# A change to a kernel

A Trainium2 kernel in raw Bass. Each change is traced through the code before it is run; then its result is given, and at the end why.

## The inputs

From the reference program:

~~~python
D_MODEL = 1024
BATCH = 1
SEQ = 512
DEPTH = 1
DEC_BATCH = 8
DEC_SEQ = 1
PAST_LEN = 4096
PAGE_SIZE = 128
MIX_WIDTH = D_MODEL
POOL_WIDTH = MIX_WIDTH // 2
POOL_GROUPS = 4
POOL_GROUP_DIM = POOL_WIDTH // POOL_GROUPS
POOL_WINDOWS = (2, 4, 8, 16)
POOL_BUF = max(POOL_WINDOWS) - 1
MLSTM_WIDTH = MIX_WIDTH - POOL_WIDTH
MLSTM_HEADS = 4
MLSTM_HEAD_DIM = MLSTM_WIDTH // MLSTM_HEADS
MLSTM_CHUNK = 64
N_MEM = 256
CA_HEADS = 4
CA_HEAD_DIM = D_MODEL // CA_HEADS
N_GROUPS = 4
EXPERTS_PER_GROUP = 4
N_EXPERTS = N_GROUPS * EXPERTS_PER_GROUP
TOP_K = 2
D_EXPERT = D_MODEL // 4
ALPHA = (2 * DEPTH) ** 0.25
BETA = (8 * DEPTH) ** -0.25
LN_EPS = 1e-5
GATE_OFF = POOL_WIDTH + 4 * MLSTM_WIDTH
IN_COLS = GATE_OFF + 2 * MLSTM_HEADS
kernel_name = "hymba_pool_mlstm_memxattn_hmoe_step"
F32 = jnp.float32
~~~

The reference program's inputs, by name, type and shape:

~~~text
x_prompt: float32 [1, 512, 1024]
x_sample: float32 [8, 1, 1024]
mem_prompt: float32 [1, 256, 1024]
cache_pool: float32 [1, 8, 15, 512]
state_mlstm_C: float32 [1, 8, 4, 128, 128]
state_mlstm_n: float32 [1, 8, 4, 128]
state_mlstm_m: float32 [1, 8, 4]
cache_mem_k: float32 [1, 8, 256, 4, 256]
cache_mem_v: float32 [1, 8, 256, 4, 256]
emb_ln_g: float32 [1024]
emb_ln_b: float32 [1024]
w_in: float32 [1, 1024, 2568]
b_i: float32 [1, 4]
b_f: float32 [1, 4]
pool_w: float32 [1, 4, 128, 128]
pool_scale: float32 [1, 512]
mlstm_norm_g: float32 [1, 512]
w_out: float32 [1, 1024, 1024]
ln1_g: float32 [1, 1024]
ln1_b: float32 [1, 1024]
ca_wq: float32 [1, 1024, 1024]
ca_wk: float32 [1, 1024, 1024]
ca_wv: float32 [1, 1024, 1024]
ca_wo: float32 [1, 1024, 1024]
ln2_g: float32 [1, 1024]
ln2_b: float32 [1, 1024]
w_gr: float32 [1, 1024, 4]
b_gr: float32 [1, 4]
w_er: float32 [1, 1024, 16]
b_er: float32 [1, 16]
w_gate: float32 [1, 16, 1024, 256]
w_up: float32 [1, 16, 1024, 256]
w_down: float32 [1, 16, 256, 1024]
ln3_g: float32 [1, 1024]
ln3_b: float32 [1, 1024]
~~~

## The kernel

This version passes the check below. Parts that the changes do not touch are left out, as marked.

~~~python
import numpy as np
import concourse.bass as bass
from concourse import mybir
from contextlib import ExitStack
F32 = mybir.dt.float32
BF16 = mybir.dt.bfloat16
U32 = mybir.dt.uint32
I32 = mybir.dt.int32
ALU = mybir.AluOpType
ACT = mybir.ActivationFunctionType
AX = mybir.AxisListType.X
D = 1024
NP_, NS = 512, 8
NTOK = NP_ + NS
NT = 5
TR = NTOK // NT
LAST = NP_ - (NT - 1) * TR
KC = D // 128
H, HD = 4, 128
PW = 512
NPOOL = 15
NM = 256
CE = 256
NE, NG, EG = 16, 4, 4
# ... lines 25 to 30 stand in the diff
LW = 3
ALPHA = 2.0 ** 0.25
LN_EPS = 1e-5
GRP = [(0, 3 * TR), (3 * TR, 2 * TR)]
COLS = 316
PADC = 16
# ... lines 37 to 49 left out
def layer_kernel(nc, a, o):
    (o_xp, o_xs, o_ppool, o_pC, o_pn, o_pm, o_pmk, o_pmv, o_spool, o_sC, o_sn, o_sm) = o
    ctx = ExitStack()
    with ctx:
        def sb(name, shape, dt=F32):
            return ctx.enter_context(nc.sbuf_tensor(name, shape, dt))
        def sem(name):
            return ctx.enter_context(nc.semaphore(name))
        def dram(name, shape, dt=F32):
            return nc.dram_tensor(name, shape, dt, kind="Internal").ap()
        qk_d = dram("qk_d", [NS, 1024])
        swc_d = dram("swc_d", [NS, H])
        sq2_d = dram("sq2_d", [NS, D])
        x2_d = dram("x2_d", [NTOK, D])
        lst_d = dram("lst_d", [NE * R, LW], U32)
        acc_d = dram("acc_d", [NTOK + R, D])
        lst_e = lst_d.rearrange("(r e) w -> r e w", e=NE)
        xn = sb("xn", [128, NT, D])
        xT = sb("xT", [128, KC, NTOK])
        wring = sb("wring", [128, WR, KC, 512])
        con = sb("con", [128, COLS])
        gb = sb("gb", [128, 2, D])
        mkT = sb("mkT", [128, KC, NM])
        mv = sb("mv", [128, 2, D])
        poolw = sb("poolw", [128, 4, 128])
# ... lines 75 to 98 left out
        uw = PADC + NTOK
# ... lines 100 to 108 left out
        earlier = lambda b: BUF[:b].count(BUF[b])
# ... lines 110 to 113 left out
        tokz = view(15854, LW * NE * R // 128, "p (j e w) -> p j e w", e=NE, w=LW)
# ... lines 115 to 123 left out
        paT = view(10464, 4160, "p (h m c) -> p h m c", h=4, m=2)
        Er = view(14830, 1024, "p (s m) -> p s m", s=4)
        qb = xT.rearrange("p k c -> p (k c)")[:, 0:4 * D].rearrange("p (s d) -> p s d", d=D)
        paz = view(14830, 2048, "p (m r c) -> p m r c", m=2, r=32)
        ctxT = mixT
        dnr = view(0, 6144, "p (s f d) -> p s f d", s=3, f=2)
# ... lines 130 to 152 left out
        lists = smp[0:C, 1056:1056 + LW * NE].rearrange("p (e w) -> p e w", w=LW)
        list1 = smp[0:C, 1106:1106 + LW]
        gate3 = smp[0:C, 1110:1113]
# ... lines 156 to 160 left out
        act_full, act_free, dve_full, dve_free = sem("act_full"), sem("act_free"), sem("dve_full"), sem("dve_free")
# ... lines 162 to 166 left out
        blk_in = [sem(f"blk_in{i}") for i in range(WR)]
# ... lines 168 to 184 left out
        sq2_out, kq_done = sem("sq2_out"), sem("kq_done")
        qb_in = [sem(f"qb_in{i}") for i in range(4)]
# ... lines 187 to 193 left out
        xg_in = [sem(f"xg_in{i}") for i in range(3)]
        dn_in = [sem(f"dn_in{i}") for i in range(3)]
# ... lines 196 to 198 left out
        y_out = [sem(f"y_out{i}") for i in range(3)]
# ... lines 200 to 203 left out
        xa_ready, tok_ready, gate_set = sem("xa_ready"), sem("tok_ready"), sem("gate_set")
# ... lines 205 to 207 left out
        at, used = {}, {}
# ... lines 209 to 221 left out
        gate_w = a["w_gate"][0].rearrange("e (p k) f -> p e k f", p=128)
        up_w = a["w_up"][0].rearrange("e (p k) f -> p e k f", p=128)
        gu_ring = wring.rearrange("p s k c -> p s (k c)").rearrange("p s (g k f) -> p s g k f", g=2, k=KC)
        down_w = a["w_down"][0].rearrange("e (f p) d -> p e f d", p=128)
        one_expert = lambda w, e: w[:, bass.ds(e, 1)].rearrange("p one k f -> p (one k) f")
# ... lines 227 to 237 left out
        def _(pe):
            na, nd = [0], [0]
            def bank_a():
                k = na[0]
                na[0] += 1
                if k >= 3:
                    pe.wait_ge(act_free, k - 2)
                return RING_A[k % 3]
            def bank_d():
                k = nd[0]
                nd[0] += 1
                if k >= 3:
                    pe.wait_ge(dve_free, k - 2)
                return RING_D[k % 3]
# ... lines 252 to 352 left out
            def scores(h):
# ... lines 354 to 364 left out
                last.then_inc(dve_full, 1)
                bk = bank_d()
                nc.tensor.transpose(bk[0:LAST, 0:128], kT[:, h, 4 * TR:NP_], ident).then_inc(dve_full, 1)
                at["keys", h] = nd[0]
            def numerators(h):
                for j in range(NT):
# ... lines 371 to 377 left out
                    last.then_inc(act_full, 1)
                at["numerators", h] = na[0]
            def state(h):
                pe.wait_ge(dve_free, at["keys", h])
# ... lines 382 to 388 left out
                last.then_inc(dve_full, 1)
                at["state", h] = nd[0]
            def transpose_heads(h, bk=None):
# ... lines 392 to 396 left out
                last.then_inc(dve_full, 1)
                at.setdefault(("heads", h), nd[0])
            def transpose_last(i):
# ... lines 400 to 403 left out
                last.then_inc(dve_full, 1)
# ... lines 405 to 431 left out
            for g in range(4):
                pe.wait_ge(dif_done, g + 1)
                for c0, cn in GRP:
                    bk = bank_a()
                    mm(bk[:, 0:cn], poolw[:, g, :], uT[:, g, PADC + c0:PADC + c0 + cn], start=True, stop=True).then_inc(act_full, 1)
            at["pool"] = na[0]
            def rows_project(t, names, src):
                for name in names:
                    w = use_block(name)
                    bk = bank_d()
                    contract(bk[0:TR, :], lambda k: src[:, k, t * TR:t * TR + TR], lambda k: w[:, k, :]).then_inc(dve_full, 1)
                    used[BI[name]] = (dve_full, nd[0])
            WO = ("wo0", "wo1")
            pe.wait_ge(act_free, na[0])
            pe.wait_ge(dve_free, nd[0])
# ... lines 447 to 456 left out
            pe.wait_ge(dve_free, at["heads", 3])
            for name, bk in zip(WO, banks):
                w = wring[:, BI[name] % WR]
                mm(bk[0:TR, :], mixT[:, KC - 1, 0:TR], w[:, KC - 1, :], start=False, stop=True).then_inc(dve_full, 1)
# ... lines 461 to 463 left out
            bk = bank_d()
            for h in range(H):
                last = nc.tensor.transpose(bk[0:NS, h * 128:h * 128 + 128], cq[:, h, :], ident)
            last.then_inc(dve_full, 1)
# ... lines 468 to 470 left out
            bk = bank_d()
            for h in range(H):
                last = nc.tensor.transpose(bk[:, h * NS:h * NS + NS], vsn[:, h * 128:h * 128 + 128], ident[0:NS, 0:NS])
            last.then_inc(dve_full, 1)
            samples_mixed = nd[0]
            rows_project(3, WO, mixT)
            transpose_x(2, x1_ready)
            pe.wait_ge(dve_free, samples_mixed)
# ... lines 479 to 482 left out
            pe.wait_ge(act_free, na[0])
            project("wq0", range(4), groups=GRP[1:2])
            project("wq1", range(4), groups=GRP[1:2])
            pe.wait_ge(act_free, na[0])
            for q in range(2):
                bk = bank_a()
                for k in range(4):
                    last = nc.tensor.transpose(bk[0:NS, k * 128:k * 128 + 128], qcT[:, 4 * q + k, NP_:NTOK], ident)
                last.then_inc(act_full, 1)
            at["sample q"] = na[0]
            project("wq1", range(4), groups=GRP[0:1])
            pe.wait_ge(act_free, na[0])
            NQ = NT * 4
            def attend(n):
                t, h = divmod(n, 4)
                bk = bank_a()
                for k in range(2):
                    last = mm(bk[0:TR, 0:NM], qcT[:, 2 * h + k, t * TR:t * TR + TR], mkT[:, 2 * h + k, :], start=(k == 0), stop=(k == 1))
                last.then_inc(act_full, 1)
# ... lines 502 to 512 stand in the diff
                for m in range(2):
                    last = mm(bk[:, 0:cn], mv[:, m, h * CE + ec * 128:h * CE + ec * 128 + 128], paT[:, h, m, c0:c0 + cn], start=(m == 0), stop=(m == 1))
                last.then_inc(act_full, 1)
            for n in range(NQ):
                attend(n)
# ... lines 518 to 530 stand in the diff
            def transpose_sample_scores():
                pe.wait_ge(k_used, NS)
                bk = bank_d()
                for m in range(2):
                    last = nc.tensor.transpose(bk[0:32, m * 128:m * 128 + 128], sS[:, m, :], ident)
                last.then_inc(dve_full, 1)
                at["sample scores"] = nd[0]
            def transpose_sample_probs():
                pe.wait_ge(s_prob, 1)
                bk = bank_d()
                for m in range(2):
                    last = nc.tensor.transpose(bk[:, m * 32:m * 32 + 32], Es[:, m * 128:m * 128 + 128], ident[0:32, 0:32])
                last.then_inc(dve_full, 1)
                at["sample probs"] = nd[0]
            CTX = MBANK[0]
            def sample_context(samples):
                pe.wait_ge(dve_free, at["sample probs"])
# ... lines 548 to 555 left out
            def transpose_context():
                pe.wait_ge(ctx_copied, 1)
                bk = bank_a()
                for ec in range(2):
                    last = nc.tensor.transpose(bk[:, ec * 256:ec * 256 + 128], ctxs[:, ec * 128:ec * 128 + 128], ident)
                last.then_inc(act_full, 1)
                at["sample context"] = na[0]
            def router(t):
                bk = bank_a()
                contract(bk[0:20, 0:TR], lambda k: wr[:, k, :], lambda k: xT[:, k, t * TR:t * TR + TR]).then_inc(act_full, 1)
                at["router", t] = na[0]
            def router_rows(t):
                pe.wait_ge(act_free, at["router", t])
                bk = bank_d()
                nc.tensor.transpose(bk[0:TR, 0:20], lgT[:, t % 2, :], ident[0:20, 0:20]).then_inc(dve_full, 1)
                at["router rows", t] = nd[0]
            def count_choices(n):
                a0, a1 = ROUTED[n]
                pe.wait_ge(mask_ready, n + 1)
                bk = bank_d()
                for t in range(a0, a1 + (a1 == NT)):
                    for i in range(min(t + 1, NT)):
                        last = mm(bk[0:TR, t * NE:t * NE + NE], (trib if i == t else onesb)[:, :], Mb16[:, i, :],
                                  start=(i == 0), stop=(i == min(t, NT - 1)))
                last.then_inc(dve_full, 1)
# ... lines 581 to 608 left out
            pe.wait_ge(act_free, na[0])
# ... lines 610 to 613 left out
            pe.wait_ge(dve_free, nd[0])
            GU = [ps[2], ps[3], ps[6]]
            YB = [ps[4], ps[5]]
            def turn_rows(e, s, k):
# ... lines 618 to 620 left out
                pe.wait_ge(xg_in[s], k * 16 + 16)
# ... lines 622 to 626 left out
            def gate_up(e, s, k):
                pe.wait_ge(blk_in[s], k * 32 + (16 * (NB // WR) + 32))
# ... lines 629 to 634 left out
            def down(e, s, k, first=False):
                pe.wait_ge(dn_in[s], k * 16 + 16)
# ... lines 637 to 657 left out
            with pe.Fori(1, 4) as i:
# ... lines 659 to 667 left out
            with pe.If(over > 0):
                with pe.Fori(0, NE) as e:
                    pe.wait_ge(ov_w, e * 48 + 48)
                    for c in range(1, NCH):
# ... lines 672 to 679 left out
                        for f in range(4):
                            last = contract(GU[0][:, f * C:f * C + C], lambda kk: gu_ring[:, 0, f // 2, kk, f % 2 * 128:f % 2 * 128 + 128],
# ... lines 682 to 684 left out
                        for q in range(2):
                            for f in range(2):
                                last = mm(YB[q][:, :], hh[:, 0, f, :], dnr[:, 0, f, q * 512:q * 512 + 512], start=(f == 0), stop=(f == 1))
                        last.then_inc(ov_y, 1)
        @block.sync
        def _(sp):
            def block_load(i):
                if i >= WR:
                    sp.wait_ge(*used[i - WR])
                sp.dma_start(wring[:, i % WR], BLOCKS[i][1]).then_inc(blk_in[i % WR], 16)
            def kv_load(n):
                if n >= 3:
                    if n - 3 < NS:
                        sp.wait_ge(k_used, n - 2)
                    else:
# ... lines 700 to 709 stand in the diff
                sp.dma_start(wring[:, 0, 2 * q:2 * q + 2, :], BLOCKS[0][1][:, 2 * q:2 * q + 2, :]).then_inc(wk_in[q] if q < 3 else blk_in[0], 16)
            block_load(1)
            xp = a["x_prompt"][0]
            for t in range(NT):
                sp.dma_start(xn[0:rows_of(t), t, :], xp[t * TR:t * TR + rows_of(t), :]).then_inc(x_in, 16)
            sp.dma_start(xn[LAST:TR, NT - 1, :], a["x_sample"][:, 0, :]).then_inc(x_in, 16)
            sp.dma_start(gb[:, 0, :], a["emb_ln_g"].partition_broadcast(128)).then_inc(emb_in, 16)
            sp.dma_start(gb[:, 1, :], a["emb_ln_b"].partition_broadcast(128)).then_inc(emb_in, 16)
            block_load(2)
            sp.dma_start(cache, a["cache_pool"][0].rearrange("b r c -> (b r) c")).then_inc(cache_in, 16)
            for i in range(3, BI["wc0"] + 1):
                block_load(i)
            sp.wait_ge(act_full, at["pool"])
            for n in range(3):
                kv_load(n)
# ... lines 725 to 736 stand in the diff
            expert_load(0, 0)
            for n in range(NS + 3, 2 * NS):
                kv_load(n)
            sp.wait_ge(v_used, NS)
            for e in range(3):
                down_load(e, e)
            for e in (1, 2):
                sp.wait_ge(*used[NB - WR + e])
                expert_load(e, e)
            def refill(e, s):
                sp.wait_ge(gu_full, e - 2)
# ... lines 748 to 757 stand in the diff
                sp.wait_ge(gu_full, NE)
                sp.wait_ge(lst_out, 16 * 2 * NT)
                sp.wait_ge(y_full, NE)
                with sp.Fori(0, NE) as e:
                    sp.wait_ge(ov_go, e * (NCH - 1) + 1)
                    sp.dma_start(gu_ring[:, 0, 0], one_expert(gate_w, e)).then_inc(ov_w, 16)
                    sp.dma_start(gu_ring[:, 0, 1], one_expert(up_w, e)).then_inc(ov_w, 16)
                    sp.dma_start(dnr[:, 0], one_expert(down_w, e)).then_inc(ov_w, 16)
                    for c in range(1, NCH):
# ... lines 767 to 770 left out
                        sp.dma_start(list1.bitcast(U32).unsqueeze(1), lst_e[c * C:c * C + C, bass.ds(e, 1), :]).then_inc(ov_idx, 16)
                sp.wait_ge(ov_go, NE * (NCH - 1) + 1)
            for s in range(3):
                sp.wait_ge(y_out[s], 16 * (6 if s == 0 else 5))
            for t in range(NT):
                sp.dma_start(xn[0:TR, t, :], acc_d[t * TR:t * TR + TR, :]).then_inc(x3_in[t], 16)
# ... lines 777 to 791 left out
        def _(act):
            nf = [0]
            steps = [0]
            A = nc.scalar.activation
            def full():
                k = nf[0]
                nf[0] += 1
                act.wait_ge(act_full, k + 1)
                return RING_A[k % 3]
# ... lines 801 to 805 left out
            for m in range(2):
                for q in range(2):
                    bk = full()
                    A(memT[:, 4 * q:4 * q + 4, m * 128:m * 128 + 128], bk[:, :].rearrange("p (k c) -> p k c", k=4), ACT.Copy).then_inc(act_free, 1)
            for name, dstn in (("k", mkn), ("v", mv)):
                for hf in range(2):
                    for m in range(2):
                        bk = full()
                        A(dstn[:, m, hf * 512:hf * 512 + 512], bk[:, :], ACT.Copy).then_inc(act_free, 1)
                        act.wait_ge(act_free, nf[0])
                        out = (o_pmk if name == "k" else o_pmv)[0, 0].rearrange("(m p) h e -> p m (h e)", p=128)
                        act.dma_start(out[:, m, hf * 512:hf * 512 + 512], dstn[:, m, hf * 512:hf * 512 + 512]).then_inc(mk_out if name == "k" else mv_out, 16)
            for m in range(2):
                for q in range(2):
                    bk = full()
                    A(mkT[:, 4 * q:4 * q + 4, m * 128:m * 128 + 128], bk[:, :].rearrange("p (k c) -> p k c", k=4), ACT.Copy).then_inc(act_free, 1)
            def take_x(t):
                for q in range(2):
                    bk = full()
                    A(xT[:, 4 * q:4 * q + 4, t * TR:t * TR + TR], bk[:, 0:4 * TR].rearrange("p (k c) -> p k c", k=4), ACT.Copy).then_inc(act_free, 1)
# ... lines 826 to 829 left out
            for c0, cn in GRP:
                bk = full()
                A(irow[:, c0:c0 + cn], bk[0:4, 0:cn], ACT.Identity, bias=colv[0:4, 8:9])
                A(frow[:, c0:c0 + cn], bk[32:36, 0:cn], ACT.Identity, bias=colv[32:36, 9:10]).then_inc(act_free, 1)
            act.wait_ge(act_free, nf[0])
            link(A(trow, frow, ACT.Abs))
            link(A(trow, trow, ACT.Exp, scale=-1.0))
            A(trow, trow, ACT.Ln, bias=1.0).then_inc(rows_act, 1)
            def take_projection(dstn, cts, scale, groups=GRP, off=0):
                for ct in cts:
                    for c0, cn in groups:
                        bk = full()
                        A(dstn[:, ct, off + c0:off + c0 + cn], bk[:, 0:cn], ACT.Copy, scale=scale).then_inc(act_free, 1)
            take_projection(qT, range(4), HD ** -0.5)
            act.wait_ge(rows_dve, 1)
            A(trow[:, 0:NP_], trow[:, 0:NP_], ACT.Exp, scale=-1.0).then_inc(rows_act, 1)
# ... lines 846 to 849 left out
            def weights(h):
                act.wait_ge(mb_full, h + 1)
                mb = MBANK[h % 2]
                act.wait_ge(dve_free, at["gcol"])
# ... lines 854 to 859 left out
            def take_numerators(h):
                if h >= 2:
                    act.wait_ge(dve_full, at["heads", h - 2])
                for j in range(NT):
                    bk = full()
                    r = rows_of(j)
                    A(hn[0:r, h % 2, j, :], bk[0:r, 0:HD + 1], ACT.Copy).then_inc(act_free, 1)
            def take_og(cts):
                for ct in cts:
                    for c0, cn in GRP:
                        bk = full()
                        A(sgT[:, ct, c0:c0 + cn], bk[:, 0:cn], ACT.Exp, scale=-1.0).then_inc(act_free, 1)
            def finish_og(cts):
                act.wait_ge(act_free, nf[0])
                x = sgT[:, cts[0]:cts[1] + 1, :]
                link(A(x, x, ACT.Ln, bias=1.0))
                A(x, x, ACT.Exp, scale=-1.0).then_inc(sig_done, 1)
            weights(0)
            act.wait_ge(sgate_dif, 1)
            A(sg8[:, 12:20], sg8[:, 12:20], ACT.Exp)
            A(sg8[:, 20:24], sg8[:, 8:12], ACT.Exp, scale=-1.0).then_inc(sgate_exp, 1)
# ... lines 881 to 894 left out
            for g in range(4):
                for c0, cn in GRP:
                    bk = full()
                    A(mixT[:, g, c0:c0 + cn], bk[:, 0:cn], ACT.Copy, scale=colv[:, g:g + 1]).then_inc(act_free, 1)
# ... lines 899 to 907 left out
            for q in range(2):
                bk = full()
                A(qs2[:, q * 512:q * 512 + 512], bk[0:NS, :], ACT.Copy).then_inc(act_free, 1)
            take_queries(1, GRP[0:1])
            def take_context(h, ec, group, samples):
                c0, cn = group
# ... lines 914 to 923 stand in the diff
                A(Er[0:TR, s, :], Er[0:TR, s, :], ACT.Copy, scale=mx4[0:TR, 8 + s:9 + s]).then_inc(prob_ready, 1)
            NQ = NT * 4
            act.wait_ge(c_store[1], 16 * BUF.count(1))
            for n in range(NQ):
                bk = full()
                act.wait_ge(nmax_done, n + 1)
# ... lines 930 to 943 stand in the diff
            A(Es, RING_D[(at["sample scores"] - 1) % 3][0:32, 0:NM], ACT.Exp, bias=mx4[0:32, 0:1], accum_out=mx4[0:32, 4:5]).then_inc(s_exp, 1)
            def take_router(t):
                bk = full()
                if t >= 2:
                    act.wait_ge(dve_full, at["router rows", t - 2])
                A(lgT[:, t % 2, :], bk[0:20, 0:TR], ACT.Identity, bias=colv[0:20, 10:11]).then_inc(act_free, 1)
            def route_exp(n):
                r = rt[:, ROUTED[n][0]:ROUTED[n][1], :]
                for i, x in enumerate((r[:, :, 20:24], r[:, :, 93:94])):
                    act.wait_ge(rt_dve, 2 * n + i + 1)
                    A(x, x, ACT.Exp).then_inc(rt_act, 1)
            def take_sample_context():
                bk = full()
                assert nf[0] == at["sample context"]
                for ec in range(2):
                    src = bk[:, ec * 256:ec * 256 + 132].rearrange("p (h r) -> p h r", h=4)[:, :, 0:32:4]
                    last = A(ctxT.rearrange("p (h e) c -> p h e c", e=2)[:, :, ec, NP_:NTOK], src, ACT.Copy)
                last.then_inc(act_free, 1)
            def turn_x(t):
                act.wait_ge(x2_ready, t + 1)
                A(xturn[0:TR, t], xn[0:TR, t, :].rearrange("p (q k) -> p k q", k=KC), ACT.Copy).then_inc(x2_turned, 1)
                act.wait_ge(x2_turned, t + 1)
                act.dma_start(x2_d[t * TR:t * TR + TR, :], xturn[0:TR, t].rearrange("p k q -> p (k q)")).then_inc(x2_out, 16)
            act.wait_ge(kq_done, NS)
            for t in range(NT):
# ... lines 969 to 971 left out
                if t == NT - 3:
                    act.wait_ge(v_used, NS)
                    act.wait_ge(sn_out, 16)
                    A(ctxs, MBANK[0][:, 0:CE], ACT.Copy).then_inc(ctx_copied, 1)
# ... lines 976 to 978 left out
                elif t == NT - 1:
# ... lines 980 to 989 left out
            def expert_in(e, s):
                act.wait_ge(xgT_full, e * 2 + 1)
                A(xgT[:, s, 0:4, :], ps[0][:, :].rearrange("p (k c) -> p k c", k=4), ACT.Copy).then_inc(xgT_act, 1)
            def expert_exp(e, s):
# ... lines 994 to 996 left out
                A(sgm[:, 0, :], GU[s][:, 0:2 * C], ACT.Exp, scale=-1.0).then_inc(sgm_ready, 1)
            def expert_out(e, s, k):
                act.wait_ge(y_full, e + 1)
                if not (isinstance(k, int) and k == 0):
                    act.wait_ge(y_out[s], k * 16)
                act.wait_ge(gate_set, e + 1)
                A(ysb[:, s, 0:512], ps[4][:, :], ACT.Copy, scale=gate3[:, s:s + 1]).then_inc(y_act, 1)
# ... lines 1004 to 1006 left out
            for t in range(NT):
                A(xn[0:TR, t, :], xn[0:TR, t, :], ACT.Copy, scale=ALPHA).then_inc(xa_ready, 1)
                act.wait_ge(xa_ready, t + 1)
                act.dma_start(acc_d[t * TR:t * TR + TR, :], xn[0:TR, t, :]).then_inc(acc_out, 16)
# ... lines 1011 to 1029 left out
            with act.If(over > 0):
                act.wait_ge(y_out[0], 96)
                with act.Fori(0, NE * (NCH - 1)) as n:
                    act.wait_ge(ov_gu, n + 1)
                    A(sgm[:, 0, :], GU[0][:, 0:2 * C], ACT.Exp, scale=-1.0).then_inc(ov_sg, 1)
            for t in range(NT):
                act.wait_ge(x3_var, t + 1)
                r = rstd[0:TR, t:t + 1]
                A(r, agg3[0:TR, t, 1:2], ACT.Sqrt, bias=eps[0:TR, :]).then_inc(x3_root, 1)
                if t < NT - 1:
                    act.wait_ge(x3_rstd, t + 1)
                    act.wait_ge(x3_centred, t + 1)
                    A(xn[0:TR, t, :], xn[0:TR, t, :], ACT.Copy, scale=r).then_inc(x3_scaled, 1)
        @block.vector
        def _(dve):
            V = nc.vector
            nf = [0]
            steps = [0]
            def full():
                k = nf[0]
                nf[0] += 1
                dve.wait_ge(dve_full, k + 1)
                return RING_D[k % 3]
# ... lines 1053 to 1083 left out
            last.then_inc(dve_free, 1)
# ... lines 1085 to 1157 left out
            def take_state(h):
# ... lines 1159 to 1162 left out
                V.tensor_copy(Cout[0:1, h % 2, HD:2 * HD], bk[0:1, HD:2 * HD]).then_inc(dve_free, 1)
# ... lines 1164 to 1186 left out
            def take_heads(h):
                bk = full()
                dve.wait_ge(sig_done, h // 2 + 1)
                V.scalar_tensor_tensor(mixT[:, 4 + h, 0:NP_], bk[:, :], colv[:, 4 + h:5 + h], sgT[:, h, 0:NP_], ALU.mult, ALU.mult).then_inc(dve_free, 1)
# ... lines 1191 to 1196 left out
            def take_last(i):
                bk = full()
                V.tensor_copy(un[0:NPOOL + NS, 256 * i:256 * i + 256], bk[0:NPOOL + NS, 0:256]).then_inc(dve_free, 1)
# ... lines 1200 to 1246 left out
            def take_logits(t):
                bk = full()
                V.tensor_copy(rt[:, t, 0:20], bk[0:TR, 0:20]).then_inc(dve_free, 1)
            def residual(t, signal, between=()):
                for q in range(2):
# ... lines 1252 to 1254 left out
                    bk = full()
                    x = xn[0:TR, t, q * 512:q * 512 + 512]
                    V.scalar_tensor_tensor(x, x, ALPHA, bk[0:TR, :], ALU.mult, ALU.add).then_inc(dve_free, 1)
                    dve.wait_ge(dve_free, nf[0])
# ... lines 1259 to 1265 left out
            bk = full()
            ck = P[0:NS, 10964:10964 + 512]
            link(V.tensor_tensor(v4(ck), v4(bk[0:NS, :]), b4(sg8[:, 16:20]), ALU.mult))
            V.tensor_tensor(vsn, vsn, ck, ALU.add).then_inc(dve_free, 1)
            dve.wait_ge(dve_free, nf[0])
# ... lines 1271 to 1284 left out
            bk = full()
            for h in range(H):
                last = V.scalar_tensor_tensor(mixT[:, 4 + h, NP_:NTOK], bk[:, h * NS:h * NS + NS], colv[:, 4 + h:5 + h], sgT[:, h, NP_:NTOK], ALU.mult, ALU.mult)
            last.then_inc(dve_free, 1)
            residual(3, x1_ready)
            residual(4, x1_ready)
            NQ = NT * 4
            def finish_probs(n):
                dve.wait_ge(act_free, at["attend", n])
                s = n % 4
                V.reciprocal(mx4[0:TR, 8 + s:9 + s], mx4[0:TR, 4 + s:5 + s]).then_inc(inv_done, 1)
# ... lines 1296 to 1313 stand in the diff
                V.tensor_reduce(mx4[0:32, 0:1], bk[0:32, 0:NM], AX, ALU.max, negate=True).then_inc(s_nmax, 1)
                dve.wait_ge(s_exp, 1)
                V.reciprocal(mx4[0:32, 8:9], mx4[0:32, 4:5]).then_inc(dve_free, 1)
                dve.wait_ge(dve_free, nf[0])
                V.tensor_scalar(Es, Es, mx4[0:32, 8:9], None, ALU.mult).then_inc(s_prob, 1)
            def take_sample_probs():
                bk = full()
# ... lines 1321 to 1324 left out
                last.then_inc(dve_free, 1)
# ... lines 1326 to 1330 left out
            def choose(n):
# ... lines 1332 to 1334 left out
                O1, O2, tmp = [r[:, :, lo:lo + 16].rearrange("p t (g j) -> p t g j", g=NG) for lo in (40, 56, 72)]
                sc4 = lambda x: x.broadcast_to([TR, T, 4])
                by_group = lambda x: x.unsqueeze(3).broadcast_to([TR, T, NG, EG])
                by_expert = lambda x: x.unsqueeze(2).broadcast_to([TR, T, NG, EG])
# ... lines 1339 to 1347 left out
                link(V.tensor_tensor(tmp, e16.rearrange("p t (g j) -> p t g j", g=NG), by_group(og), ALU.mult))
# ... lines 1349 to 1370 left out
            def list_rows(n):
# ... lines 1372 to 1374 left out
                base = con[0:TR, 296:312].unsqueeze(1).broadcast_to([TR, T, NE])
# ... lines 1376 to 1379 left out
                last.then_inc(dve_free, 1)
                dve.wait_ge(dve_free, nf[0])
# ... lines 1382 to 1386 left out
            def choose_now(n):
                dve.wait_ge(dve_free, nf[0])
# ... lines 1389 to 1423 left out
            def expert_out(e, s, k):
                dve.wait_ge(y_full, e + 1)
                if not (isinstance(k, int) and k == 0):
                    dve.wait_ge(y_out[s], k * 16)
                dve.wait_ge(gate_set, e + 1)
                V.tensor_scalar(ysb[:, s, 512:D], ps[5][:, :], gate3[:, s:s + 1], None, ALU.mult).then_inc(y_dve, 1)
# ... lines 1430 to 1450 left out
            with dve.If(over > 0):
                dve.wait_ge(y_out[0], 96)
                with dve.Fori(0, NE * (NCH - 1)) as n:
# ... lines 1454 to 1467 left out
                    V.tensor_scalar(ysb[:, 0, 512:D], ps[5][:, :], list1[:, 1:2], None, ALU.mult).then_inc(ov_yc, 1)
# ... lines 1469 to 1484 left out
        def _(pool):
            G = nc.gpsimd
# ... lines 1487 to 1491 left out
            link(G.memset(half[:, :], -0.5))
            G.memset(eps[:, :], LN_EPS)
            G.memset(onesb[:, :], 1.0)
            link(G.memset(wg[:, :, :], 0.0))
# ... lines 1496 to 1506 left out
            def norm_rstd():
# ... lines 1508 to 1510 left out
                link(G.tensor_scalar(x, agg[0:TR, 1:2], LN_EPS, None, ALU.add))
                G.tensor_tensor(x, x, half[0:TR, 0:1], ALU.pow).then_inc(rstd_ready, 1)
# ... lines 1513 to 1520 left out
            for t in range(1, NT):
                norm_rstd()
            G.memset(uT[:, :, 0:PADC], 0.0)
            G.memset(pp[:, :, 0:PADC], 0.0)
            G.memset(hn[:, :, :, :], 1.0)
            G.memset(gcol[:, :], 1.0)
            G.memset(vn[:, :, :, HD:HD + 1], 1.0)
            G.memset(tokz[:, :, :, 0:2], 0.0)
            G.iota(tokz[:, :, :, 2].bitcast(I32), pattern=[[1, R // 128], [0, NE]], base=NTOK, channel_multiplier=R // 128).then_inc(memset_done, 1)
            pool.wait_ge(memset_done, 1)
            pool.dma_start(lst_d.rearrange("(p r) w -> p (r w)", p=128), tokz.bitcast(U32).rearrange("p j e w -> p (j e w)")).then_inc(lst_zero, 16)
            def masks(h):
                offs = [0]
                for t in range(NT):
                    offs.append(offs[-1] + NP_ - t * TR)
                for t in range(NT):
                    pool.wait_ge(dve_free, at["scores", h, t])
                    r = rows_of(t)
                    blk = pst[0:r, offs[t]:offs[t] + r]
                    G.affine_select(blk, blk, pattern=[[1, r]], compare_op=ALU.is_ge, fill=0.0, base=0, channel_multiplier=-1).then_inc(sel_done, 1)
            def head_rstd(h, n, m):
                pool.wait_ge(hs_var, h + 1)
                link(G.tensor_scalar(den[0:n, 1, 0:m], hagg[0:n, 0:m, 1:2].rearrange("p t c -> p (t c)"), LN_EPS, None, ALU.add))
                G.tensor_tensor(den[0:n, 1, 0:m], den[0:n, 1, 0:m], half[0:n, 0:m], ALU.pow).then_inc(hs_rstd, 1)
            def state_out(h):
                pool.wait_ge(dve_free, at["state", h])
                pool.dma_start(o_pC[0, 0, h], Cout[:, h % 2, 0:HD]).then_inc(c_out[h % 2], 16)
                pool.dma_start(o_pn[0, 0, h:h + 1], Cout[0:1, h % 2, HD:2 * HD]).then_inc(c_out[h % 2], 16)
            def load_state(b):
# ... lines 1550 to 1553 left out
                pool.dma_start(qk_b[i], qk_d[b].partition_broadcast(128)).then_inc(c_in[i], 16)
            def update_state(b):
# ... lines 1556 to 1559 left out
                G.tensor_tensor(c, c, wv, ALU.mult)
                link(G.tensor_tensor(k, k, vv, ALU.mult))
                G.tensor_tensor(c, c, k, ALU.add).then_inc(cupd_done, 1)
                pool.wait_ge(cupd_done, b + 1)
                pool.dma_start(o_sC[0, b].rearrange("h v k -> v h k"), c).then_inc(c_store[BUF[b]], 16)
            def window_sums(g):
# ... lines 1566 to 1568 left out
                add_windows(G.tensor_tensor, g, link).then_inc(usum_done, 1)
# ... lines 1570 to 1579 left out
            pool.dma_start(wcb[:, :, :].rearrange("p b h -> p (b h)"), swc_d.rearrange("b h -> (b h)").partition_broadcast(128)).then_inc(bounce, 16)
# ... lines 1581 to 1603 left out
            def norm_vectors(gname, bname):
                pool.dma_start(gb[:, 0, :], a[gname][0].partition_broadcast(128)).then_inc(gb_in, 16)
                pool.dma_start(gb[:, 1, :], a[bname][0].partition_broadcast(128)).then_inc(gb_in, 16)
# ... lines 1607 to 1610 left out
            pool.wait_ge(dve_free, at["last u", 1])
# ... lines 1612 to 1622 left out
            pool.dma_start(o_xp[0, 0:(NT - 1) * TR, :], a["ln3_b"][0].partition_broadcast((NT - 1) * TR)).then_inc(beta_out, 16)
            pool.wait_ge(act_free, at["sample q"])
            pool.dma_start(sq2_d, qs2).then_inc(sq2_out, 16)
            for b in range(NS):
                pool.wait_ge(kv_in[b % 3], 16 * (b // 3 + 1))
                pool.wait_ge(qb_in[b % 4], 16 * (b // 4 + 1))
# ... lines 1629 to 1635 stand in the diff
            pool.wait_ge(tok_ready, 2)
            def scatter_lists(n):
                pool.wait_ge(dst_ready, n + 1)
                for t in range(*ROUTED[n]):
                    for k in range(2):
                        pool.indirect_dma_start(out=lst_d, out_offset=bass.IndirectOffsetOnAxis(ap=dst[:, k, t:t + 1], axis=0),
                                                in_=tokg[:, t, k, :].bitcast(U32), in_offset=None).then_inc(lst_out, 16)
# ... lines 1643 to 1648 left out
            pool.wait_ge(lst_out, 16 * 2 * NT)
            pool.dma_start(lists.bitcast(U32), lst_e[0:C, :, :]).then_inc(idx_in, 16)
            pool.wait_ge(idx_in, 16)
            pool.wait_ge(x2_out, 16 * NT)
            def gather(e):
                s = e % 3
# ... lines 1655 to 1674 stand in the diff
                set_gate(e)
            norm_vectors("ln3_g", "ln3_b")
            for e in range(3, NE + 2):
                if e < NE:
                    gather(e)
# ... lines 1680 to 1682 left out
                if 3 <= e - 2 < NE:
                    set_gate(e - 2)
            for e in range(NE - 3, NE):
# ... lines 1686 to 1688 left out
            with pool.If(over > 0):
                pool.wait_ge(xgT_full, 2 * NE)
                pool.wait_ge(y_out[(NE - 1) % 3], 16 * ((NE - 1) // 3 + 1))
                def step(i, done):
                    G.tensor_tensor(turn[:, i:i + 1], turn[:, 3:4], turn[:, 3:4], ALU.mult).then_inc(done, 1)
# ... lines 1694 to 1696 left out
                with pool.Fori(0, NE * (NCH - 1)) as n:
                    pool.wait_ge(ov_idx, n * 16 + 16)
                    step(0, ov_turn)
                    pool.indirect_dma_start(out=xg[:, 0, :], out_offset=None, in_=x2_d,
                                            in_offset=bass.IndirectOffsetOnAxis(ap=list1[:, 0:1].bitcast(U32), axis=0)).then_inc(ov_x, 16)
                    pool.wait_ge(ov_yc, n + 1)
                    step(1, ov_back)
                    pool.indirect_dma_start(out=acc_d, out_offset=bass.IndirectOffsetOnAxis(ap=list1[:, 2:3].bitcast(U32), axis=0),
                                            in_=ysb[:, 0, :], in_offset=None, compute_op=ALU.add).then_inc(ov_out, 16)
# ... lines 1706 to 1726 left out
~~~

## The check

Each version is built for the chip and then run in the instruction-level simulator with its race detector on. The run must end, and the outputs must be finite and agree with the reference within bounds. A version can fail by a data race, a semaphore race, a deadlock, NaN or inf, wrong values, a read of memory that it has not written, or a refusal by the build. The simulator fills memory that was never written with NaN and refuses most reads of bytes that still belong to an earlier tile.

## Change 1, to the kernel above

~~~diff
--- before.py
+++ after.py
@@ -25,6 +25,7 @@
 DE = 256
 C = 128
 NCH = -(-NTOK // C)
+ORDER = [j % NG * EG + j // NG for j in range(NE)]
 R = NCH * C
 WR = 3
 ROUTED = [(0, 2), (2, 3), (3, 4), (4, NT)]
@@ -502,11 +503,11 @@
                 at["attend", n] = na[0]
             def transpose_probs(n):
                 pe.wait_ge(prob_ready, n + 1)
-                bk = bank_a()
+                bk = bank_d()
                 for m in range(2):
                     last = nc.tensor.transpose(bk[:, m * TR:m * TR + TR], Er[0:TR, n % 4, m * 128:m * 128 + 128], ident[0:TR, 0:TR])
-                last.then_inc(act_full, 1)
-                at["probs", n] = na[0]
+                last.then_inc(dve_full, 1)
+                at["probs", n] = nd[0]
             def context(h, ec, group):
                 c0, cn = group
                 bk = bank_a()
@@ -518,13 +519,13 @@
                 if n >= 3:
                     transpose_probs(n - 3)
                 if n >= 16:
-                    pe.wait_ge(act_free, at["probs", 11])
+                    pe.wait_ge(dve_free, at["probs", 11])
                     for g in (2 * (n - 16), 2 * (n - 16) + 1):
                         context(g // 2, g % 2, GRP[0])
             contexts_early = na[0]
             for n in range(NQ - 3, NQ):
                 transpose_probs(n)
-            pe.wait_ge(act_free, at["probs", NQ - 1])
+            pe.wait_ge(dve_free, at["probs", NQ - 1])
             for g in range(8):
                 context(g // 2, g % 2, GRP[1])
             contexts_late = na[0]
@@ -700,10 +701,10 @@
                         sp.wait_ge(v_used, n - 3 - NS + 1)
                 sp.dma_start(kvr[:, n % 3], kv_src[n].rearrange("(m p) h e -> p m (h e)", p=128)).then_inc(kv_in[n % 3], 16)
             def expert_load(e, s):
-                sp.dma_start(gu_ring[:, s, 0], one_expert(gate_w, e)).then_inc(blk_in[s], 16)
-                sp.dma_start(gu_ring[:, s, 1], one_expert(up_w, e)).then_inc(blk_in[s], 16)
+                sp.dma_start(gu_ring[:, s, 0], one_expert(gate_w, ORDER[e])).then_inc(blk_in[s], 16)
+                sp.dma_start(gu_ring[:, s, 1], one_expert(up_w, ORDER[e])).then_inc(blk_in[s], 16)
             def down_load(e, s):
-                sp.dma_start(dnr[:, s], one_expert(down_w, e)).then_inc(dn_in[s], 16)
+                sp.dma_start(dnr[:, s], one_expert(down_w, ORDER[e])).then_inc(dn_in[s], 16)
             for m in range(2):
                 sp.dma_start(memn[:, m, :], a["mem_prompt"][0, m * 128:m * 128 + 128, :]).then_inc(mem_in[m], 16)
             for q in range(4):
@@ -725,12 +726,14 @@
             block_load(BI["wc1"])
             sp.wait_ge(*used[BI["wq1"]])
             sp.wait_ge(sq2_out, 16)
-            for b in range(NS):
-                if b >= 4:
-                    sp.wait_ge(kq_done, b - 3)
+            for b in range(4):
                 sp.dma_start(qb[:, b % 4], sq2_d[b].partition_broadcast(128)).then_inc(qb_in[b % 4], 16)
-                if b >= 2:
-                    kv_load(b + 1)
+            for b in range(4, NS):
+                sp.wait_ge(kq_done, b - 3)
+                sp.dma_start(qb[:, b % 4], sq2_d[b].partition_broadcast(128)).then_inc(qb_in[b % 4], 16)
+                kv_load(b - 1)
+            kv_load(NS - 1)
+            kv_load(NS)
             kv_load(NS + 1)
             kv_load(NS + 2)
             sp.wait_ge(*used[NB - WR])
@@ -748,10 +751,8 @@
                 expert_load(e, s)
                 sp.wait_ge(y_full, e - 2)
                 down_load(e, s)
-            with sp.Fori(0, 4) as i:
-                for u in range(3):
-                    refill(i * 3 + (3 + u), u)
-            refill(NE - 1, (NE - 1) % 3)
+            for e in range(3, NE):
+                refill(e, e % 3)
             sp.wait_ge(flag_ready, 1)
             over = sp.value_load(flag[0:1, 0:1], min_val=0, max_val=1)
             with sp.If(over > 0):
@@ -914,10 +915,6 @@
                 bk = full()
                 cn -= samples
                 A(ctxT[:, 2 * h + ec, c0:c0 + cn], bk[:, 0:cn], ACT.Copy).then_inc(act_free, 1)
-            def take_probs(n):
-                t, h = divmod(n, 4)
-                bk = full()
-                A(paT[:, h, :, t * TR:t * TR + TR], bk[:, 0:2 * TR].rearrange("p (m c) -> p m c", m=2), ACT.Copy).then_inc(act_free, 1)
             def scale_probs(n):
                 act.wait_ge(inv_done, n + 1)
                 s = n % 4
@@ -930,14 +927,10 @@
                 A(Er[0:TR, n % 4, :], bk[0:TR, 0:NM], ACT.Exp, bias=mx4[0:TR, n % 4:n % 4 + 1], accum_out=mx4[0:TR, 4 + n % 4:5 + n % 4]).then_inc(act_free, 1)
                 if n >= 1:
                     scale_probs(n - 1)
-                if n >= 3:
-                    take_probs(n - 3)
                 if n >= 16:
                     for g in (2 * (n - 16), 2 * (n - 16) + 1):
                         take_context(g // 2, g % 2, GRP[0], 0)
             scale_probs(NQ - 1)
-            for n in range(NQ - 3, NQ):
-                take_probs(n)
             for g in range(8):
                 take_context(g // 2, g % 2, GRP[1], NS)
             act.wait_ge(s_nmax, 1)
@@ -1296,18 +1289,27 @@
             def sample_scores(b):
                 dve.wait_ge(kq_done, b + 1)
                 V.tensor_reduce(sS[:, :, 4 * b:4 * b + 4], kvr[:, b % 3].rearrange("p m (h e) -> p m h e", h=4), AX, ALU.add).then_inc(k_used, 1)
-            later = (8, 10, 12, 14, 16, 18)
+            def take_probs(n):
+                t, h = divmod(n, 4)
+                bk = full()
+                assert nf[0] == at["probs", n]
+                V.tensor_copy(paT[:, h, :, t * TR:t * TR + TR], bk[:, 0:2 * TR].rearrange("p (m c) -> p m c", m=2)).then_inc(dve_free, 1)
+            later = (8, 11, 14, 16, 18)
             for n in range(NQ):
                 k = at["attend", n] - 1
                 dve.wait_ge(act_full, k + 1)
                 V.tensor_reduce(mx4[0:TR, n % 4:n % 4 + 1], RING_A[k % 3][0:TR, 0:NM], AX, ALU.max, negate=True).then_inc(nmax_done, 1)
                 if n >= 1:
                     finish_probs(n - 1)
+                if n >= 3:
+                    take_probs(n - 3)
                 if n in later:
                     sample_scores(later.index(n))
             finish_probs(NQ - 1)
-            sample_scores(NS - 2)
-            sample_scores(NS - 1)
+            for n in range(NQ - 3, NQ):
+                take_probs(n)
+            for b in range(len(later), NS):
+                sample_scores(b)
             def sample_softmax():
                 bk = full()
                 assert nf[0] == at["sample scores"]
@@ -1629,7 +1631,7 @@
                 x = kvr[:, b % 3]
                 G.tensor_tensor(x, x, qb[:, b % 4:b % 4 + 1].broadcast_to([128, 2, D]), ALU.mult).then_inc(kq_done, 1)
             pool.wait_ge(sq2_out, 16)
-            pool.wait_ge(act_free, at["probs", 4 * NT - 1])
+            pool.wait_ge(dve_free, at["probs", 4 * NT - 1])
             G.memset(paz, 0.0).then_inc(paz_zero, 1)
             for w in (0, 2):
                 G.iota(tokg[:, :, :, w].bitcast(I32), pattern=[[TR, NT], [0, 2]], base=0, channel_multiplier=1).then_inc(tok_ready, 1)
@@ -1655,20 +1657,20 @@
                 if e >= 3:
                     pool.wait_ge(xgT_full, 2 * (e - 2))
                 pool.indirect_dma_start(out=xg[:, s, :], out_offset=None, in_=x2_d,
-                                        in_offset=bass.IndirectOffsetOnAxis(ap=lists[:, e, 0:1].bitcast(U32), axis=0)).then_inc(xg_in[s], 16)
+                                        in_offset=bass.IndirectOffsetOnAxis(ap=lists[:, ORDER[e], 0:1].bitcast(U32), axis=0)).then_inc(xg_in[s], 16)
             def set_gate(e):
                 if e >= 3:
                     pool.wait_ge(y_act, e - 2)
                     pool.wait_ge(y_dve, e - 2)
-                G.tensor_copy(gate3[:, e % 3:e % 3 + 1], lists[:, e, 1:2]).then_inc(gate_set, 1)
+                G.tensor_copy(gate3[:, e % 3:e % 3 + 1], lists[:, ORDER[e], 1:2]).then_inc(gate_set, 1)
             def scatter(e):
                 pool.wait_ge(y_act, e + 1)
                 pool.wait_ge(y_dve, e + 1)
                 if e == 0:
                     pool.wait_ge(acc_out, 16 * NT)
-                else:
-                    pool.wait_ge(y_out[(e - 1) % 3], 16 * ((e - 1) // 3 + 1))
-                pool.indirect_dma_start(out=acc_d, out_offset=bass.IndirectOffsetOnAxis(ap=lists[:, e, 2:3].bitcast(U32), axis=0),
+                elif e >= NG:
+                    pool.wait_ge(y_out[(e - NG) % 3], 16 * ((e - NG) // 3 + 1))
+                pool.indirect_dma_start(out=acc_d, out_offset=bass.IndirectOffsetOnAxis(ap=lists[:, ORDER[e], 2:3].bitcast(U32), axis=0),
                                         in_=ysb[:, e % 3, :], in_offset=None, compute_op=ALU.add).then_inc(y_out[e % 3], 16)
             for e in range(3):
                 gather(e)
~~~

### Trace

1. The hunks, in order.
- `ORDER` is new: j=0..15 gives 0,4,8,12,1,5,9,13,2,6,10,14,3,7,11,15.
- PE `transpose_probs` moves from `bank_a`/`act_full` to `bank_d`/`dve_full`; two PE waits move to `dve_free`.
- SP expert and down loads index by `ORDER[e]`. The `qb`/`kv_load` loop is split. `refill` is unrolled.
- ACT loses `take_probs`. DVE gains it, writing `paT`; `later` shrinks to five entries.
- The Pool wait before the `paz` memset moves to `dve_free`.
- Gather, gate and scatter use `ORDER[e]`; scatter waits for scatter e-4 instead of e-1.

2. Do the ring counts agree? In the attend loop PE now takes one `bank_a` per attend, plus contexts from n=16, and ACT calls `full()` in the same order. On D, PE's transposes 0..19 are matched by DVE's `take_probs` 0..19, each ending in `dve_free`, with `assert nf[0] == at["probs", n]`. Sample scores come after on both sides. Both rings lose or gain 20 on both ends, so the later asserts on `at["sample context"]` and `at["sample scores"]` stay consistent.

3. Can the loop lock? At n=3, PE issues attend(3) and then waits `prob_ready >= 1`. That comes from ACT's scale_probs(0) in trip 1, which needs `inv_done >= 1` from DVE trip 1. DVE trip 3 reduces attend(3), finishes 2, and takes transpose 0, which is already reachable. At n=16, PE issues attend(16) and transpose 13, then waits for `dve_free` of probs 11, taken in DVE trip 14. In the tail, DVE takes 17, 18, 19 before the remaining sample scores, so PE's wait for probs 19 does not depend on them. No cycle appears.

4. The removed ACT `take_probs` carried an `act_full` wait. Does anything still keep exp(n) from overwriting `Er[n % 4]` while transpose n-4 reads it? ACT waits `nmax_done >= n+1`. DVE issues that reduction after take_probs(n-4) in trip n-1, and that one waited on the `dve_full` of transpose n-4. For n=4: transpose 0, take 0 in DVE trip 3, reduce 4, exp 4. An explicit semaphore chain closes it.

5. `paT` now has a new writer. Its storage is words 10464..14623 of a shared area, and ACT waited `c_store[1]` before its loop while DVE does not. But take_probs(0) waits on PE's transpose, which waited on `prob_ready`, which ACT raises after that `c_store` wait. The chain carries over whatever ACT had waited for. `ck` at 10964 is DVE's own earlier scratch and its reader is fenced by `dve.wait_ge(dve_free, nf[0])`. Operands are one fp32 PSUM input and an fp32 SBUF output, legal for VectorE.

6. Readers of `paT`: GRP[0] has columns 0..311, thus t=0..2 and n=0..11, covered by `at["probs", 11]`. GRP[1] is covered by `at["probs", NQ - 1]`. Pool's memset of `paz` at 14830 overlays `Er`; `dve_free` of probs 19 implies transpose 19 has read `Er`. Closed.

7. SP loads. New order: qb 0..3; then b=4: `kq_done >= 1`, qb 4, kv 3 (`k_used >= 1`); b=5: kv 4 (2); b=6: kv 5 (3); b=7: `kq_done >= 4`, kv 6 (4); then kv 7 (5), kv 8 (6), kv 9 (7), kv 10 (8). Is kq_done 4 reachable? Pool's b=3 needs kv 3 and qb 3, both issued already. DVE runs scores 0..4 at n=8,11,14,16,18 and 5,6,7 afterwards, eight in all. None missing, none doubled.

8. `refill`: the old loop covered 3..14 and then 15; `range(3, NE)` covers 3..15 with the same slots e%3. `ORDER` is a permutation, and weights, token list, gate and destination all use it. The overflow loop uses plain e in weights and lists alike, which agrees with itself.

9. Scatter semaphores. For e=4 the wait is `y_out[0] >= 16`, while scatter 3 also increments `y_out[0]`. Could scatter 3's increments satisfy it in part? Scatter 3 is issued only after `y_act >= 4` and `y_dve >= 4`, and expert_out(3) with k=1 waited `y_out[0] >= 16`. Scatter 0 therefore completed before scatter 3 was issued. For e=15 the wait is `y_out[2] >= 64`, scatters 2,5,8,11; scatter 14 was preceded by expert_out(14) waiting 4*16 on slot 2. No semaphore race follows, and `ysb` reuse remains guarded.

10. Data of the scatters. Up to four accumulates, e-3..e, may be in flight. The Trainium skill's DMA page says that an accumulate reads its destination and writes later, so another write in between is lost, even from the same ring. Do the four share a token row? Four consecutive entries of `ORDER` lie in four groups, and `choose` multiplies `e16` by `by_group(og)`, which points to both choices lying in one chosen group. The next expert of that group is e+4, which waits. Real token rows are disjoint as far as the printed lines show.

11. Padding rows are different. `tokz[..., 2]` is iota with `pattern=[[1, R // 128], [0, NE]]`, so list position r of every expert names row NTOK+r. With about 65 tokens per 128-row list, positions near 100 are padded in several experts at once, and scatters e-1 and e both accumulate into `acc_d[NTOK+100]` unordered. The values are harmless: the gate is 0, and the outputs load only `acc_d` rows 0..519. Whether the race detector reports this depends on how it follows an indirect accumulate. `scatter_lists` issues several unordered indirect writes to `lst_d` in the passing kernel, so it does not charge each one with the whole tensor; it either resolves rows or is lenient on such writes.

12. The overflow branch waits by name only for scatter 15 (`y_out[0] >= 96`) before its accumulates, not for 13 and 14. Scatter 15's own wait covers scatter 11. This matters only if some expert exceeds 128 tokens, about twice the mean.

13. Weighing: the attend rework, loads and semaphores close. The riskiest new access is the concurrent `acc_d` accumulate. For token rows it is closed by the group-disjoint `ORDER` and the wait on e-NG; padding rows overlap without affecting any output. The forecast leans to a pass, with a data race on those rows as the main alternative.

Verdict before the run: it passes the check (chance of passing: 62 in 100).

### Result

The version failed with a data race.

~~~text
RaceCondition: Single-core race (core 0)
READ(acc_d) without proper synchronization with prior op WRITE(acc_d) that updates y_out0 to 16, but this READ only waited on y_out0 >= 0. Both are SDMA packets (numbered per (queue, engine) ring, over the whole run, in the order their producers registered them): prior is packet #87 on SWDGE queue 0 (qPoolDynamic) engine 6; current is packet #89 on SWDGE queue 0 (qPoolDynamic) engine 6: same ring (engine 6), but no packet from #87 up to (not including) #89 carries DMB, and a bit on the later packet itself orders nothing before it. Remedy: DMB on the earlier packet (or one between them) if the  [cut]
Prior Instruction I-5261 :  PL DMACopy out=[dt.float32@acc_d_set:[[1024, 1160], [1, 1024]]] in=[dt.float32@P_set+13728:[[21038, 128], [1, 1024]], dt.uint32@smp_set+1058:[[2560, 128], [1, 1]], R[Pool_last_index_5259]] queue=qPoolDynamic mode=Copy oob_is_err=True cce_op=AluOpType.add single_packet=False ant_dge_precooked=False  update:S[y_out0]+=16
Current Instruction I-5273 :  PL DMACopy out=[dt.float32@acc_d_set:[[1024, 1160], [1, 1024]]] in=[dt.float32@P_set+14752:[[21038, 128], [1, 1024]], dt.uint32@smp_set+1070:[[2560, 128], [1, 1]], R[Pool_last_index_5271]] queue=qPoolDynamic mode=Copy oob_is_err=True cce_op=AluOpType.add single_packet=False ant_dge_precooked=False  update:S[y_out1]+=16
~~~

## Trying a fix

Step 11 likely names it: `smp` columns 1058 and 1070 identify scatters 0 and 1 (lists 0 and 4), so `elif e >= NG` allowed both on `acc_d`. The message, cut in its remedy, prints no row. Separate padding rows keep the overlap; the overflow branch gets waits that name scatters 13 and 14 too.

~~~diff
--- before.py
+++ after.py
@@ -64,5 +64,5 @@
         x2_d = dram("x2_d", [NTOK, D])
         lst_d = dram("lst_d", [NE * R, LW], U32)
-        acc_d = dram("acc_d", [NTOK + R, D])
+        acc_d = dram("acc_d", [NTOK + R + (NE - 1) * C, D])
         lst_e = lst_d.rearrange("(r e) w -> r e w", e=NE)
         xn = sb("xn", [128, NT, D])
@@ -1529,5 +1529,5 @@
             G.memset(vn[:, :, :, HD:HD + 1], 1.0)
             G.memset(tokz[:, :, :, 0:2], 0.0)
-            G.iota(tokz[:, :, :, 2].bitcast(I32), pattern=[[1, R // 128], [0, NE]], base=NTOK, channel_multiplier=R // 128).then_inc(memset_done, 1)
+            G.iota(tokz[:, :, :, 2].bitcast(I32), pattern=[[1, R // 128], [C, NE]], base=NTOK, channel_multiplier=R // 128).then_inc(memset_done, 1)
             pool.wait_ge(memset_done, 1)
             pool.dma_start(lst_d.rearrange("(p r) w -> p (r w)", p=128), tokz.bitcast(U32).rearrange("p j e w -> p (j e w)")).then_inc(lst_zero, 16)
@@ -1691,5 +1691,6 @@
             with pool.If(over > 0):
                 pool.wait_ge(xgT_full, 2 * NE)
-                pool.wait_ge(y_out[(NE - 1) % 3], 16 * ((NE - 1) // 3 + 1))
+                for s in range(3):
+                    pool.wait_ge(y_out[s], 16 * (6 if s == 0 else 5))
                 def step(i, done):
                     G.tensor_tensor(turn[:, i:i + 1], turn[:, 3:4], turn[:, 3:4], ALU.mult).then_inc(done, 1)
~~~

Expert x now pads its first 128 positions in rows 520 + 128x to 647 + 128x, disjoint between experts; the last row named is 3079 of 3080. Token rows rest on the group order, and the overflow branch waits for every scatter. The main risks are a detector that charges a scatter with the whole tensor, and left-out lines that fill only the old padding rows. A pass is somewhat likelier than not. Chance of passing: 62 in 100.

The patched version passed the check.

The pass confirms that separate padding rows end the reported race (not run on a chip). The patch ends the sharing of padding rows among the sixteen scatters and keeps them concurrent; it gives up 1,920 more rows of `acc_d`. The overflow waits on all three `y_out` answer step 12. No run tested them alone, nor shows that the branch ran.

## Why change 1 failed

The rule that decides is from the Trainium skill's DMA page: an accumulate reads its destination and writes it later, and nothing holds the bytes in between, even on one ring. Before the change, the `else` branch made each scatter wait for the one before it. On a chip the lost additions would fall in rows that the final loads, rows 0 to 519, never read, with gate 0.

The trace in hindsight. Step 11 found the overlap, but left open whether the detector would report it. It used `scatter_lists` as evidence that the detector "either resolves rows or is lenient". Those are plain writes without `compute_op`, apparently to a separate list slot per choice, so a detector that resolves rows passes them and still reports the padding rows. Harmless values do not excuse a race, since the check fails any data race.

Step 13 called the accumulate "closed" for token rows and weighed the padding rows only as an alternative. Step 10's argument on token rows is consistent with the patched version, which leaves them untouched. Its count is too high, though: `scatter(e)` waits for `y_act` and `y_dve` of `expert_out(e)`, which waited `y_out[s] >= k * 16` and so for scatter e-3, as step 9 itself used; at most three accumulates, e-2 to e, are in flight.

Step 12's remark that the overflow branch waits by name only for scatter 15 is answered by the patched version's waits; no run shown settles that branch.

To carry over. When a change lets indirect accumulates overlap, check that every row they name is disjoint, padding rows included; a zero addend or an unread row does not stop the race detector from reporting them.
